# A change to a kernel

A Trainium2 kernel in raw Bass. Each change is traced through the code before it is run; then its result is given, and at the end why.

## The inputs

From the reference program:

~~~python
D_MODEL = 1024
BATCH = 1
SEQ = 512
DEPTH = 4
CHUNK = 64
N_MIXERS = 3
EPS = 1e-6
N_FOX = (DEPTH + 2) // 3
N_S5 = (DEPTH + 1) // 3
N_POOL = DEPTH // 3
FOX_HEADS = 16
FOX_HEAD_DIM = D_MODEL // FOX_HEADS
Q_BLOCK = 128
FOX_IN = 3 * D_MODEL + FOX_HEADS
FORGET_BIAS_CENTER = 3.0
S5_GROUP = 16
S5_GROUPS = D_MODEL // S5_GROUP
S5_STATE = 64
S5_DT_MIN = 1e-3
S5_DT_MAX = 1e-1
POOL_WINDOWS = (2, 4, 8, 16)
POOL_GROUPS = len(POOL_WINDOWS)
POOL_WIDTH = D_MODEL // POOL_GROUPS
D_FF = -(-8 * D_MODEL // (3 * 256)) * 256
F32 = jnp.float32
DEPTH_2 = 2
MLA_HEADS = 8
QK_NOPE_DIM = 64
QK_ROPE_DIM = 32
V_HEAD_DIM = 64
Q_LORA_RANK = 256
KV_LORA_RANK = 128
QK_HEAD_DIM = QK_NOPE_DIM + QK_ROPE_DIM
D_ATTN = MLA_HEADS * V_HEAD_DIM
ROPE_THETA = 10000.0
SSD_HEADS = 8
SSD_HEAD_DIM = 64
SSD_GROUPS = 2
SSD_STATE = 128
CONV_WIDTH = 4
CHUNK_2 = 128
D_SSD = SSD_HEADS * SSD_HEAD_DIM
D_CONV = D_SSD + 2 * SSD_GROUPS * SSD_STATE
D_MIX = D_ATTN + D_SSD
N_MOD = 6
def setup_inputs(seed=0):
    out = dict(first_inputs(seed))
    for name, value in second_inputs(seed + 1).items():
        if name != "x":
            out[name + "_2"] = value
    return out
def setup_inputs(seed=0):
    import zlib
    import numpy as np
    out = dict(_drawn_inputs(seed))
    spreads = {}
    factors = {'s5_a_re': 8.0,
     'pool_b': 8.0,
     'norm2_w_2': 2.722,
     'b_ada_2': 3.353,
     'q_a_norm_w_2': 8.0,
     'kv_a_norm_w_2': 8.0,
     'q_nope_norm_w_2': 8.0,
     'q_pe_norm_w_2': 8.0,
     'k_nope_norm_w_2': 8.0,
     'k_pe_norm_w_2': 8.0,
     'conv_b_2': 8.0,
     'd_skip_2': 3.04,
     'ssd_norm_w_2': 3.938}
    for name, (base, spread) in spreads.items():
        noise = np.random.default_rng([zlib.crc32(name.encode()), seed]).standard_normal(out[name].shape)
        drawn = base * np.exp(spread * noise) if base else spread * noise
        out[name] = __import__('jax').numpy.asarray(drawn.astype(out[name].dtype))
    for name, factor in factors.items():
        out[name] = (out[name] * factor).astype(out[name].dtype)
    return out
~~~

## The kernel

This version passes the check below. Parts that the changes do not touch are left out, as marked.

~~~python
import itertools
from contextlib import ExitStack, contextmanager
import numpy as np
import concourse.bass as bass
from concourse import mybir
F32 = mybir.dt.float32
F32R = mybir.dt.float32r
BF16 = mybir.dt.bfloat16
I32 = mybir.dt.int32
ALU = mybir.AluOpType
ACT = mybir.ActivationFunctionType
AX = mybir.AxisListType
P = 128
S = 512
ST = S // P
# ... lines 16 to 41 left out
        self.sem = sem
        self.done = 0
    def at(self, n):
        return n + self.done
SEMAPHORES = """
# ... lines 47 to 52 left out
    cb_ready acsT_ready xdtd_ready bt_ready2 st_ready am_ready decay_ready xdt_ready l_ready sc_ready
# ... lines 54 to 63 left out
        self.sem, self.base, self.k = sem, 0, 0
# ... lines 65 to 77 left out
    at, n = {}, 0
    for name, rows in (("mix", 32), ("ffn", 32), ("final", 8), ("s5_d", 8), ("pool_b", 8), ("pool_s", 8)):
        at[name] = n
# ... lines 81 to 83 left out
        at[name] = n
# ... lines 85 to 87 left out
        at[name] = n
# ... lines 89 to 114 left out
    at, n = {}, 0
    for k, v in parts.items():
        at[k] = (n, n + v.shape[1])
        n += v.shape[1]
    return at, np.concatenate(list(parts.values()), axis=1).astype(np.float32)
# ... lines 120 to 126 left out
class Machine:
# ... lines 128 to 135 left out
        def at(name, floats, shape, dt=F32):
            return nc.alloc_sbuf_tensor_at(name, shape, dt, offset=base + 4 * floats)
# ... lines 138 to 178 left out
        self.both = sb("both", [P, 4 * ST])
# ... lines 180 to 193 left out
        self.ps = ctx.enter_context(nc.psum_tensor("ps", [P, 8, S], F32))
# ... lines 195 to 197 left out
        self.sem = {name: c.sem for name, c in self.counts.items()}
# ... lines 199 to 211 left out
    def at(self, name, n):
        return n + self.counts[name].done
# ... lines 214 to 227 left out
    def keep_warm(self, bank, n):
        for _ in range(n):
            self.nc.tensor.matmul(self.ps[:, bank, :], self.identb[:], self.pastb[:].rearrange("p (a n) -> p a n", a=1).broadcast_to([P, ST, P]), start=True, stop=True)
# ... lines 231 to 297 left out
class Stats:
    def __init__(self, m, known=False):
        self.m, self.known = m, known
    def tensor(self, e):
# ... lines 302 to 305 left out
        if not self.known:
            last.then_inc(m.sem["sums_done"], 1)
            m.keep_warm(6, 3)
# ... lines 309 to 312 left out
        m.keep_warm(7, 15)
# ... lines 314 to 582 left out
        at = lambda tile, n, off=0: flat[:, tile * S + off:tile * S + off + n]
# ... lines 584 to 630 left out
        tr, mm, ps, ident = nc.tensor.transpose, nc.tensor.matmul, m.ps, m.c("ident")
# ... lines 632 to 724 left out
        act, ps = nc.scalar.activation, m.ps
# ... lines 726 to 792 left out
        sm, ps = self.sm, m.ps
# ... lines 794 to 964 left out
    before = after = None
# ... lines 966 to 1287 left out
class SplitDown(Split):
# ... lines 1289 to 1298 left out
    def tensor(self, e):
# ... lines 1300 to 1313 left out
        if self.last:
            m.keep_warm(6, 12)
# ... lines 1316 to 1474 left out
        out, at = m.ps[:, 2 + t % 2, 0:n], slice(t * P, n)
# ... lines 1476 to 1675 left out
        bank = m.ps[:, 2 + t % 2, :]
        mm(bank[:, 0:n], self.up.q(m, s)[:, t * P:n], self.up.k(m, s)[:, 0:n], start=True, stop=False)
        mm(bank[:, t * P:n], m.identb[:], m.futureb[:], start=False, stop=True).then_inc(m.sem["logits_ready"], 1)
class SplitProject(Split):
# ... lines 1680 to 1687 left out
    def tensor(self, e):
# ... lines 1689 to 1700 left out
        m.keep_warm(6, 20)
# ... lines 1702 to 1956 left out
        at = 0 if j == 0 else D_XBC + 256 * (j - 2) if j < 6 else D_ZI + 256 * (j - 6)
# ... lines 1958 to 2044 left out
            e.wait_ge(m.sem["rms_spread"], m.at("rms_spread", 2))
            for k in range(DK):
                last = stt(m.x[:, k, :], m.x[:, k, :], m.col("final", k), m.ps[:, 5, :], ALU.mult, ALU.mult)
            last.then_inc(m.sem["x_scaled"], 1)
            e.wait_ge(m.sem["x_scaled"], m.at("x_scaled", 1))
        self.ahead(e, 1, "vector")
        nc.vector.tensor_scalar(self.sp.y, m.ps[0:MR, 4, :], m.heads[0:MR, 2 * self.l:2 * self.l + 1], None, ALU.add).then_inc(m.sem["sp_y"], 1)
        self.ahead(e, 2, "vector")
        e.wait_ge(m.sem["sp_y"], m.at("sp_y", 1))
        self.sp.vector(e)
        self.ahead(e, 3, "vector")
        def normed(i):
            e.wait_ge(m.sem["lstd_ready"], m.at("lstd_ready", i + 1))
            m.dve(e, nc.vector.reciprocal(self.rs[i][:], self.rs[i][:]))
            for t in ((0, 1), (2,))[i]:
                col = m.col("q_a", 2 * self.l + t) if i == 0 else m.col("kv_a", self.l)
                last = stt(m.lat[:, t, :], m.lat[:, t, :], col, self.rs[i][:], ALU.mult, ALU.mult)
            m.dve(e, last)
        def conv(t):
            if t % 2 == 0:
                e.wait_ge(m.sem["quad_taken"], m.at("quad_taken", 3 + t // 2))
            w = lambda i: m.col("conv_w", (CONVW * self.l + i) * 8 + t)
            o = m.tile(29 + t)
            m.dve(e, nc.vector.tensor_scalar(o, self.pad[:, t, 0:S], w(0), None, ALU.mult))
            for i in range(1, CONVW):
                ins = stt(o, self.pad[:, t, i:i + S], w(i), o, ALU.mult, ALU.add)
                if i < CONVW - 1:
                    m.dve(e, ins)
            ins.then_inc(m.sem["conv_ready"], 1)
        normed(0)
        self.ahead(e, 4, "vector")
        conv(0)
        normed(1)
        self.ahead(e, 5, "vector")
        for t in range(1, 4):
            conv(t)
        self.ahead(e, 6, "vector")
        for t in range(4, 8):
            conv(t)
    def end(self):
        super().end()
        self.norm.end()
        self.sp.end()
        finish(self.m, quad_taken=8, conv_ready=8, pads_clear=1, wf_high=1, wf_low=1, lsq_ready=2, lsq_used=3, lstd_ready=2, x_scaled=self.l == 0)
class Ssd(Stage):
    def __init__(self, m, l):
        super().__init__(m)
        self.l = l
        at = m.tile
        self.adt, self.acs, self.cmask = m.sg[0:MR, 0, 0, :], m.sg[0:MR, 0, 1, :], m.sg[0:MR, 1, 0, :]
        self.dt = m.sg[0:MR, 1, 1, :]
        self.am = [at(20)[0:MR], m.rstd[0:MR, :]]
        self.btok = at(38, 2).rearrange("p g (c n) -> p g c n", c=ST)
        self.cb = [at(40), at(41)]
        self.eh, self.lh, self.sc, self.cth = [at(42), at(43)], [at(44), at(45)], [at(46), at(47)], [at(48), at(49)]
        self.st = [None, at(50), at(51), at(52)]
        self.xdt, self.xdtd = [at(t) for t in range(4)], [at(4 + t) for t in range(4)]
        self.z, self.y = (lambda t: at(16 + t)), (lambda t: at(8 + t))
        self.xs = lambda t: at(29 + t)
        self.bT = lambda g: at(33 + g)
        self.cT = lambda g: at(35 + g)
        sm = m.small
        self.dtT, self.acsT = sm[:, 0:32], sm[:, 32:64]
        self.nacs, self.dec, self.cd = sm[:, 64:96], sm[:, 96:128], sm[:, 128:160]
        self.na = sm[0:MR, 160:161]
    def tensor(self, e):
        m, nc = self.m, self.m.nc
        ident = m.c("ident")
        tr, mm = nc.tensor.transpose, nc.tensor.matmul
        ps = m.ps
        for g in range(2):
            for c in range(ST):
                cs = slice(c * P, (c + 1) * P)
                last = mm(ps[:, g, cs], self.bT(g)[:, cs], self.cT(g)[:, cs], start=True, stop=True)
            last.then_inc(m.sem["cb_done"], 1)
        for g in range(2):
            for c in range(ST):
                last = tr(ps[:, 2 + g, c * P:(c + 1) * P], self.bT(g)[:, c * P:(c + 1) * P], ident)
            last.then_inc(m.sem["bt_done"], 1)
        for c in range(ST):
# ... lines 2125 to 2130 stand in the diff
            for c in range(ST):
                last = tr(ps[:, 0, 32 * i + 8 * c:32 * i + 8 * c + 8], src[0:MH, c * P:(c + 1) * P], ident[0:MH, 0:MH])
        last.then_inc(m.sem["rows_turned"], 1)
# ... lines 2134 to 2139 stand in the diff
            if due(c - 1):
                e.wait_ge(m.sem["st_ready"], m.at("st_ready", c - 1))
            for g in range(2):
                last = mm(ps[:, 2 + c % 2, g * 256:(g + 1) * 256], self.btok[:, g, c, :], self.xdtd[c][:, g * 256:(g + 1) * 256], start=True, stop=True)
            last.then_inc(m.sem["st_done"], 1)
        def spread(h):
            b = 6 if h % 2 else 0
            e.wait_ge(m.sem["am_ready"], m.at("am_ready", h + 1))
            if h == 0:
                e.wait_ge(m.sem["decay_ready"], m.at("decay_ready", 1))
            if h == 1:
                e.wait_ge(m.sem["xdt_ready"], m.at("xdt_ready", ST))
            if due(h - 1):
                e.wait_ge(m.sem["l_ready"], m.at("l_ready", h - 1))
            mm(ps[:, b, :], m.ones[0:MH, :], self.am[h % 2][0:MH], start=True, stop=True).then_inc(m.sem["bc_ready"], 1)
            mm(ps[:, b + 1, :], m.ones[32:MR, :], self.am[h % 2][32:MR], start=True, stop=False)
            mm(ps[:, b + 1, :], m.identb[:], m.pastb[:].rearrange("p (a n) -> p a n", a=1).broadcast_to([P, ST, P]), start=False, stop=True).then_inc(m.sem["bm_ready"], 1)
        def out(h):
            bank = 4 + (h // 2) % 2
            e.wait_ge(m.sem["sc_ready"], m.at("sc_ready", h + 1))
            e.wait_ge(m.sem["cth_ready"], m.at("cth_ready", h + 1))
            e.wait_ge(m.sem["st_ready"], m.at("st_ready", ST - 1))
            if h == 0:
                e.wait_ge(m.sem["xdt_ready"], m.at("xdt_ready", ST))
            if due(h // 2 - 1):
                e.wait_ge(m.sem["y_gated"], m.at("y_gated", h // 2 - 1))
            r = 64 * (h % 2)
            for c in range(ST):
                cs, hs = slice(c * P, (c + 1) * P), slice(h * 64, (h + 1) * 64)
                last = mm(ps[r:r + 64, bank, cs], self.xdt[c][:, hs], self.sc[h % 2][:, cs], start=True, stop=c == 0)
                if c:
                    last = mm(ps[r:r + 64, bank, cs], self.st[c][:, hs], self.cth[h % 2][:, cs], start=False, stop=True)
            last.then_inc(m.sem["yh_done"], 1)
        spread(0)
        for h in range(MH):
            if h + 1 < MH:
# ... lines 2176 to 2184 stand in the diff
        act(self.na, m.heads[0:MR, 2 * self.l + 1:2 * self.l + 2], ACT.Exp).then_inc(m.sem["a_ready"], 1)
        for g in range(2):
            e.wait_ge(m.sem["cb_done"], m.at("cb_done", g + 1))
            act(self.cb[g], m.ps[:, g, :], ACT.Copy).then_inc(m.sem["cb_ready"], 1)
        for g in range(2):
            e.wait_ge(m.sem["bt_done"], m.at("bt_done", g + 1))
            act(self.btok[:, g], m.ps[:, 2 + g, :].rearrange("p (c n) -> p c n", c=ST), ACT.Copy).then_inc(m.sem["bt_ready2"], 1)
        e.wait_ge(m.sem["last_spread"], m.at("last_spread", 1))
        act(self.cd, m.ps[:, 1, 0:32], ACT.Exp).then_inc(m.sem["cd_ready"], 1)
        e.wait_ge(m.sem["dec_arg"], m.at("dec_arg", 1))
        act(self.dec, self.dec, ACT.Exp).then_inc(m.sem["decay_ready"], 1)
        for h in range(MH):
            b = 6 if h % 2 else 0
            e.wait_ge(m.sem["bc_ready"], m.at("bc_ready", h + 1))
            if due(h - 1):
                e.wait_ge(m.sem["cth_ready"], m.at("cth_ready", h - 1))
            act(self.eh[h % 2], m.ps[:, b, :], ACT.Exp).then_inc(m.sem["e_ready"], 1)
            e.wait_ge(m.sem["bm_ready"], m.at("bm_ready", h + 1))
            if due(h - 1):
                e.wait_ge(m.sem["sc_ready"], m.at("sc_ready", h - 1))
            for c in range(ST):
                last = act(self.lh[h % 2][:, c * P:(c + 1) * P], m.ps[:, b + 1, c * P:(c + 1) * P], ACT.Exp, bias=self.nacs[:, 8 * c + h:8 * c + h + 1])
            last.then_inc(m.sem["l_ready"], 1)
        for t in range(4):
            e.wait_ge(m.sem["y_gated"], m.at("y_gated", t + 1))
            if due(t - 1):
                e.wait_ge(m.sem["ysq_used"], m.at("ysq_used", t - 1))
            act(m.sq[:, t % 2, :], self.y(t), ACT.Square).then_inc(m.sem["ysq_ready"], 1)
            if t % 2:
                e.wait_ge(m.sem["ysq_used"], m.at("ysq_used", t + 1))
                act(self.eh[t // 2], m.ps[:, 2 + t // 2, :], ACT.Sqrt, bias=m.eps[:, 0:1], scale=1 / 256).then_inc(m.sem["ystd_ready"], 1)
    def gpsimd(self, e):
        m, nc = self.m, self.m.nc
        tt = nc.gpsimd.tensor_tensor
        for h in range(MH):
            g = h // 4
            e.wait_ge(m.sem["e_ready"], m.at("e_ready", h + 1))
            if due(h - 1):
                e.wait_ge(m.sem["yh_done"], m.at("yh_done", h - 1))
            tt(self.cth[h % 2], self.cT(g), self.eh[h % 2], ALU.mult).then_inc(m.sem["cth_ready"], 1)
    def vector(self, e):
        m, nc = self.m, self.m.nc
        tt, ts, stt = nc.vector.tensor_tensor, nc.vector.tensor_scalar, nc.vector.scalar_tensor_tensor
        do = lambda ins: m.dve(e, ins)
        e.wait_ge(m.sem["a_ready"], m.at("a_ready", 1))
        do(nc.vector.memset(self.cmask, 1.0))
        do(nc.vector.memset(self.cmask.rearrange("p (c n) -> p c n", c=ST)[:, :, 0:1], 0.0))
        do(ts(self.na, self.na, -1.0, None, ALU.mult))
        do(ts(self.adt, self.dt, self.na, None, ALU.mult))
        nc.vector.tensor_tensor_scan(self.acs, self.cmask, self.adt, 0.0, ALU.mult, ALU.add).then_inc(m.sem["acs_ready"], 1)
        e.wait_ge(m.sem["rows_turned"], m.at("rows_turned", 1))
        nc.vector.tensor_copy(m.small[:, 0:64], m.ps[:, 0, 0:64]).then_inc(m.sem["acsT_ready"], 1)
        e.wait_ge(m.sem["acsT_ready"], m.at("acsT_ready", 1))
        do(ts(self.nacs, self.acsT, -1.0, None, ALU.mult))
        e.wait_ge(m.sem["cd_ready"], m.at("cd_ready", 1))
        tt(self.dec, m.ps[:, 1, 0:32], self.acsT, ALU.subtract).then_inc(m.sem["dec_arg"], 1)
        wide = lambda a: a.rearrange("p (h a) -> p h a", a=1).broadcast_to([P, MH, 64])
        three = lambda a: a.rearrange("p (h n) -> p h n", h=MH)
        def am(h):
            if due(h - 1):
                e.wait_ge(m.sem["bm_ready"], m.at("bm_ready", h - 1))
            ts(self.am[h % 2], self.acs, m.c("sel")[0:MR, h:h + 1], -1.0, ALU.mult, ALU.mult).then_inc(m.sem["am_ready"], 1)
        am(0)
        am(1)
        for c in range(ST):
            e.wait_ge(m.sem["xt_done"], m.at("xt_done", c + 1))
            tt(three(self.xdt[c]), three(m.ps[:, 4 + c, :]), wide(self.dtT[:, 8 * c:8 * c + 8]), ALU.mult).then_inc(m.sem["xdt_ready"], 1)
        e.wait_ge(m.sem["decay_ready"], m.at("decay_ready", 1))
        e.wait_ge(m.sem["xdt_ready"], m.at("xdt_ready", ST))
        for c in range(ST - 1):
            tt(three(self.xdtd[c]), three(self.xdt[c]), wide(self.dec[:, 8 * c:8 * c + 8]), ALU.mult).then_inc(m.sem["xdtd_ready"], 1)
        for c in range(ST - 1):
            e.wait_ge(m.sem["st_done"], m.at("st_done", c + 1))
            bank = m.ps[:, 2 + c % 2, :]
            if c == 0:
                nc.vector.tensor_copy(self.st[1], bank).then_inc(m.sem["st_ready"], 1)
            else:
                e.wait_ge(m.sem["st_ready"], m.at("st_ready", c))
                do(tt(three(self.st[c + 1]), three(self.st[c]), wide(self.cd[:, 8 * c:8 * c + 8]), ALU.mult))
                tt(self.st[c + 1], self.st[c + 1], bank, ALU.add).then_inc(m.sem["st_ready"], 1)
        def gate(t):
            e.wait_ge(m.sem["yh_done"], m.at("yh_done", 2 * t + 2))
            y = self.y(t)
            do(stt(y, self.xs(t), m.dskip[:, 4 * self.l + t:4 * self.l + t + 1], m.ps[:, 4 + t % 2, :], ALU.mult, ALU.add))
            tt(y, y, self.z(t), ALU.mult).then_inc(m.sem["y_gated"], 1)
        for h in range(MH):
            e.wait_ge(m.sem["l_ready"], m.at("l_ready", h + 1))
            if due(h - 1):
                e.wait_ge(m.sem["yh_done"], m.at("yh_done", h - 1))
            tt(self.sc[h % 2], self.lh[h % 2], self.cb[h // 4], ALU.mult).then_inc(m.sem["sc_ready"], 1)
            if h + 2 < MH:
                am(h + 2)
            if h % 2 == 0 and h:
                gate(h // 2 - 1)
        gate(3)
        for g in range(2):
            e.wait_ge(m.sem["ystd_ready"], m.at("ystd_ready", g + 1))
            do(nc.vector.reciprocal(self.eh[g], self.eh[g]))
            for t in (2 * g, 2 * g + 1):
                last = stt(self.z(t), self.y(t), m.col("ssd_n", 4 * self.l + t), self.eh[g], ALU.mult, ALU.mult)
        do(last)
    def end(self):
        finish(self.m, cb_done=2, bt_done=2, xt_done=ST, acs_ready=1, cb_ready=2, rows_turned=1, acsT_ready=1, last_spread=1,
               xdtd_ready=ST - 1, bt_ready2=2, st_ready=ST - 1, st_done=ST - 1, am_ready=MH, decay_ready=1, xdt_ready=ST, l_ready=MH,
               bc_ready=MH, bm_ready=MH, sc_ready=MH, cth_ready=MH, y_gated=4, yh_done=MH, ysq_ready=4, ysq_used=4,
               a_ready=1, cd_ready=1, dec_arg=1, e_ready=MH, ystd_ready=2)
class LatentUp(Stage):
    n = 2
    N = len(LATENT_TILES)
    def __init__(self, m, l):
        super().__init__(m)
        self.l = l
        self.raw = [m.lat[:, 3, :]] + [m.tile(37 + n) for n in range(1, self.N)]
        self.pe, self.turned = [m.tile(48 + i) for i in range(3)], [m.tile(51 + i) for i in range(3)]
        self.tok_v = m.tile(20, 4)
        self.packed = m.arena[:, 51 * S:54 * S]
    @staticmethod
    def q(m, h):
        return m.tile(h)[0:QH]
    @staticmethod
    def k(m, h):
        return m.tile(8 + h)[0:QH]
    def load(self, j, slot):
        d = self.m.d
        if j == 0:
            return [(slot[:, 0:1536].rearrange("p (k n) -> p k n", k=2), d["w_q_up_2"][self.l].rearrange("(k p) n -> p k n", p=P))]
        src = d["w_kv_up_2"][self.l].rearrange("p (h n) -> p h n", h=MH)
        return [(slot[:, 512 * i:512 * i + 512].rearrange("p (h n) -> p h n", h=MH), src[:, :, NOPE * i:NOPE * i + NOPE]) for i in range(2)]
    def gather(self, n):
        r, w = LATENT_TILES[n]
        a = 30 - r if w == NOPE else 62 + 28 - r
        return self.m.c("gather")[:, a:a + 32]
    def square(self, n):
        return self.m.sg[:, n // 2 % 2, n % 2, :]
    def tensor(self, e):
        m, nc = self.m, self.m.nc
        mm, ps = nc.tensor.matmul, m.ps
        nope, pe = (self.packed[:, a:b].rearrange("p (k n) -> p k n", k=2) for a, b in ((0, 1024), (1024, 1536)))
        wk, wv = (m.w[(self.c0 + 1) % 2][:, 512 * i:512 * i + 512] for i in range(2))
# ... lines 2324 to 2329 stand in the diff
            if n == 4:
                self.landed(e, 1, (self.c0 + 1) % 2)
            if n >= 5:
                e.wait_ge(m.sem["raw_taken"], m.at("raw_taken", n - 4))
            out = ps[:, n % 4, :]
            if n < 3:
                for k in range(2):
                    last = mm(out, pe[:, k, P * n - P:P * n], m.lat[:, k, :], start=k == 0, stop=k == 1)
            else:
                i = (n - 3) // 2
                if n % 2:
                    for k in range(2):
                        last = mm(out, nope[:, k, P * i:P * i + P], m.lat[:, k, :], start=k == 0, stop=k == 1)
                else:
                    last = mm(out, wk[:, P * i:P * i + P], m.lat[:, 2, :], start=True, stop=True)
            last.then_inc(m.sem["raw_ready"], 1)
            if n >= 3:
                stats(n - 3)
        for n in range(self.N - 3, self.N):
            stats(n)
        for t in range(ST):
            if t >= 2:
                e.wait_ge(m.sem["lv_taken"], m.at("lv_taken", t - 1))
            last = mm(ps[:, 4 + t % 2, :], m.lat[:, 2, t * P:(t + 1) * P], wv, start=True, stop=True)
# ... lines 2354 to 2359 stand in the diff
            if i == 0:
                e.wait_ge(m.sem["lv_taken"], m.at("lv_taken", ST))
            if i == 2:
                e.wait_ge(m.sem["rot_taken"], m.at("rot_taken", 1))
            mm(ps[:, 4 + i % 2, :], m.c("rot"), self.pe[i], start=True, stop=True).then_inc(m.sem["rot_done"], 1)
        for n in range(self.N):
            if n < 4:
                e.wait_ge(m.sem["raw_taken"], m.at("raw_taken", self.N - 1))
            else:
                e.wait_ge(m.sem["normed"], m.at("normed", n - 3))
# ... lines 2370 to 2375 stand in the diff
        for n in range(self.N):
            if n:
                e.wait_ge(m.sem["raw_ready"], m.at("raw_ready", n))
            if n >= 4:
                e.wait_ge(m.sem["isq_used"], m.at("isq_used", n - 3))
            act(self.square(n), m.ps[:, n % 4, :] if n else self.raw[0], ACT.Square).then_inc(m.sem["isq_ready"], 1)
        e.wait_ge(m.sem["isq_used"], m.at("isq_used", self.N))
        act(m.std[0:32, :], m.ps[0:32, 6, :], ACT.Sqrt, bias=m.eps[0:32, 0:1]).then_inc(m.sem["stat_std"], 1)
        for t in range(2):
            e.wait_ge(m.sem["lv_done"], m.at("lv_done", t + 1))
            act(self.tok_v[:, t, :], m.ps[:, 4 + t % 2, :], ACT.Copy).then_inc(m.sem["lv_taken"], 1)
        e.wait_ge(m.sem["stat_inv"], m.at("stat_inv", 1))
        act(m.stat2[0:32, :], m.std[0:32, :], ACT.Copy).then_inc(m.sem["stat_high"], 1)
        for t in range(2, 4):
            if t < ST - 1:
                e.wait_ge(m.sem["lv_done"], m.at("lv_done", t + 1))
            else:
                e.wait_ge(m.chunk_done, self.c0 + 2)
            act(self.tok_v[:, t, :], m.ps[:, 4 + t % 2, :], ACT.Copy).then_inc(m.sem["lv_taken"], 1)
        e.wait_ge(m.sem["key_turned"], m.at("key_turned", 1))
        for h in range(MH):
            last = act(self.k(m, h)[NOPE:QH, :], self.pe[0][0:ROPE, :], ACT.Copy)
        m.acts(e, last)
    def gpsimd(self, e):
        m, nc = self.m, self.m.nc
        self.landed(e, 0, self.c0 % 2)
        src = m.w[self.c0 % 2][:, 0:1536].rearrange("p (a n) -> p a n", a=2 * MH)
        nc.gpsimd.tensor_copy(self.packed[:, 1024:1536].rearrange("p (a n) -> p a n", a=2 * MH), src[:, :, NOPE:QH]).then_inc(m.sem["packed"], 1)
        nc.gpsimd.tensor_copy(self.packed[:, 0:1024].rearrange("p (a n) -> p a n", a=2 * MH), src[:, :, 0:NOPE]).then_inc(m.sem["packed"], 1)
        for i in range(3):
            e.wait_ge(m.sem["rot_done"], m.at("rot_done", i + 1))
            nc.gpsimd.tensor_tensor(self.pe[i], self.pe[i], m.rope[:, 0, :], ALU.mult).then_inc(m.sem["cos_done"], 1)
    def vector(self, e):
        m, nc = self.m, self.m.nc
        tt, stt = nc.vector.tensor_tensor, nc.vector.scalar_tensor_tensor
        for n in range(1, self.N):
            e.wait_ge(m.sem["isq_ready"], m.at("isq_ready", n + 1))
            nc.vector.tensor_copy(self.raw[n], m.ps[:, n % 4, :]).then_inc(m.sem["raw_taken"], 1)
        e.wait_ge(m.sem["stat_std"], m.at("stat_std", 1))
        nc.vector.reciprocal(m.std[0:32, :], m.std[0:32, :]).then_inc(m.sem["stat_inv"], 1)
        e.wait_ge(m.sem["stat_high"], m.at("stat_high", 1))
        nc.vector.tensor_tensor(m.stat2[32:64, :], m.std[0:32, :], m.stat2[0:32, :].bitcast(F32), ALU.subtract).then_inc(m.sem["stat_ready"], 1)
        e.wait_ge(m.sem["raw_taken"], m.at("raw_taken", self.N - 1))
        def turn(i):
            e.wait_ge(m.sem["rot_done"], m.at("rot_done", i + 1))
            tt(self.turned[i], m.rope[:, 1, :], m.ps[:, 4 + i % 2, :], ALU.mult).then_inc(m.sem["rot_taken"], 1)
        def add(i):
            e.wait_ge(m.sem["rot_taken"], m.at("rot_taken", i + 1))
            e.wait_ge(m.sem["cos_done"], m.at("cos_done", i + 1))
            if i == 0:
                tt(self.pe[0], self.pe[0], self.turned[0], ALU.add).then_inc(m.sem["key_turned"], 1)
                return
            for r in range(4):
                rows = slice(ROPE * r, ROPE * r + ROPE)
                last = tt(self.q(m, 4 * (i - 1) + r)[NOPE:QH, :], self.pe[i][rows, :], self.turned[i][rows, :], ALU.add)
            return last
        for n in range(self.N):
            e.wait_ge(m.sem["stat_spread"], m.at("stat_spread", n + 1))
            bank = m.ps[:, n % 4, :]
            if n < 3:
                stt(self.pe[n], self.raw[n], m.col("qp" if n else "kp", self.l), bank, ALU.mult, ALU.mult).then_inc(m.sem["normed"], 1)
                continue
            i, key = (n - 3) // 2, (n - 3) % 2
            w = m.col("kn" if key else "qn", self.l)
            for r in range(2):
                rows = slice(NOPE * r, NOPE * r + NOPE)
                out = (self.k if key else self.q)(m, 2 * i + r)[0:NOPE, :]
                last = stt(out, self.raw[n][rows, :], w[rows, :], bank[rows, :], ALU.mult, ALU.mult)
            last.then_inc(m.sem["normed"], 1)
            if 4 <= n < 7:
                turn(n - 4)
            if 7 <= n < 10:
                add(n - 7)
        e.wait_ge(m.sem["normed"], m.at("normed", self.N))
    def end(self):
        n = self.N
        finish(self.m, raw_taken=n - 1, raw_ready=n - 1, isq_ready=n, isq_used=n, lv_taken=ST, lv_done=ST - 1, stat_ready=1, stat_inv=1, stat_high=1,
               stat_std=1, normed=n, stat_spread=n, rot_taken=3, rot_done=3, cos_done=3, key_turned=1, packed=2)
class TwoStats:
    def __init__(self, m):
        self.m = m
    def tensor(self, e):
# ... lines 2458 to 2463 left out
        m.keep_warm(6, 8)
# ... lines 2465 to 2469 left out
        m.keep_warm(7, 12)
# ... lines 2471 to 2569 left out
        a.after, b.before = b, a
# ... lines 2571 to 2602 left out
        att.after, proj.before = proj, att
# ... lines 2604 to 2630 left out
~~~

## The check

Each version is built for the chip and then run in the instruction-level simulator with its race detector on. The run must end, and the outputs must be finite and agree with the reference within bounds. A version can fail by a data race, a semaphore race, a deadlock, NaN or inf, wrong values, a read of memory that it has not written, or a refusal by the build. The simulator fills memory that was never written with NaN and refuses most reads of bytes that still belong to an earlier tile. The race detector takes semaphore waits and drains, with what follows from them, as order. Queue order serves between TensorE's matmuls and transposes, except in the row-tile case below; on another engine it does not order a compute instruction's write after an earlier compute instruction's read, whatever the distance. It also counts as data races, when nothing orders them, two engines on one PSUM bank and 32-partition quadrant, reads included; two matmuls from different row tiles of one tiling mode into one bank and quadrant; and two Pool instructions in which different Q7 cores both read or both write the same 16 partitions, the cores being counted from each operand's start partition. A wait on an engine's compute instruction covers its earlier compute instructions. Most reads of SBUF or PSUM bytes last written under another tensor's name are refused, padding included.

## Change 1, to the kernel above

~~~diff
--- before.py
+++ after.py
@@ -2125,6 +2125,7 @@
             for t in range(4):
                 last = tr(ps[:, 4 + c, t * P:(t + 1) * P], self.xs(t)[:, c * P:(c + 1) * P], ident)
             last.then_inc(m.sem["xt_done"], 1)
+        m.keep_warm(7, 6)
         e.wait_ge(m.sem["acs_ready"], m.at("acs_ready", 1))
         e.wait_ge(m.sem["cb_ready"], m.at("cb_ready", 1))
         for i, src in enumerate((self.dt, self.acs)):
@@ -2134,6 +2135,7 @@
         e.wait_ge(m.sem["acsT_ready"], m.at("acsT_ready", 1))
         e.wait_ge(m.sem["cb_ready"], m.at("cb_ready", 2))
         mm(ps[:, 1, 0:32], m.c("last"), self.acsT, start=True, stop=True).then_inc(m.sem["last_spread"], 1)
+        m.keep_warm(7, 14)
         for c in range(ST - 1):
             e.wait_ge(m.sem["xdtd_ready"], m.at("xdtd_ready", c + 1))
             e.wait_ge(m.sem["bt_ready2"], m.at("bt_ready2", 2))
@@ -2176,9 +2178,12 @@
                 spread(h + 1)
             out(h)
         for t in range(4):
+            if t > 1:
+                m.keep_warm(7, 4)
             e.wait_ge(m.sem["ysq_ready"], m.at("ysq_ready", t + 1))
             last = mm(ps[:, 2 + t // 2, :], m.ones[:], m.sq[:, t % 2, :], start=t % 2 == 0, stop=t % 2 == 1)
             last.then_inc(m.sem["ysq_used"], 1)
+        m.keep_warm(7, 20)
     def scalar(self, e):
         m, nc = self.m, self.m.nc
         act = nc.scalar.activation
@@ -2324,6 +2329,7 @@
         def stats(n):
             e.wait_ge(m.sem["isq_ready"], m.at("isq_ready", n + 1))
             mm(ps[0:32, 6, :], self.gather(n), self.square(n), start=n == 0, stop=n == self.N - 1).then_inc(m.sem["isq_used"], 1)
+        m.keep_warm(7, 20)
         for n in range(1, self.N):
             if n == 1 or n == 3:
                 e.wait_ge(m.sem["packed"], m.at("packed", 1 + n // 3))
@@ -2354,6 +2360,7 @@
             if t < ST - 1:
                 last.then_inc(m.sem["lv_done"], 1)
         last.then_inc(m.chunk_done, 2)
+        m.keep_warm(7, 12)
         e.wait_ge(m.sem["stat_ready"], m.at("stat_ready", 1))
         def rotate(i):
             e.wait_ge(m.sem["normed"], m.at("normed", i + 1))
@@ -2370,6 +2377,9 @@
             mm(ps[:, n % 4, :], m.spread[:, n * P:(n + 1) * P], m.stat2[0:64, :], start=True, stop=True).then_inc(m.sem["stat_spread"], 1)
             if 3 <= n < 6:
                 rotate(n - 3)
+            if n >= 6:
+                m.keep_warm(7, 2)
+        m.keep_warm(7, 30)
     def scalar(self, e):
         m, nc = self.m, self.m.nc
         act = nc.scalar.activation
~~~

### Trace

1. The hunks, in diff order. Every one adds `m.keep_warm(bank, n)`, which issues n matmuls into `self.ps[:, bank, :]` with `start=True, stop=True`, over 512 fp32 columns on 128 partitions. No hunk adds a wait or an increment.
 - Ssd.tensor, after the `xt_done` loop: bank 7, 6 matmuls.
 - Ssd.tensor, after the `last_spread` matmul: bank 7, 14 matmuls.
 - Ssd.tensor tail: bank 7, 4 matmuls before t = 2 and t = 3, then 20 after the loop.
 - LatentUp.tensor: bank 7, 20 before the raw loop, 12 after the `chunk_done` increment, 2 per trip for n >= 6, and 30 at the end.

2. Operands. `keep_warm` uses `m.identb` and the broadcast `m.pastb`, the pair that `spread` in Ssd already multiplies into `ps[:, b + 1, :]`. The output is one whole bank in PSUM, 2 KiB per partition, which TensorE may write. Legality closes.

3. First Ssd hunk. What does bank 7 hold there? The loop before it runs `tr(ps[:, 4 + c, t * P:(t + 1) * P], ...)` for c = 0..3:
 - c = 0 fills bank 4 and xt_done becomes 1.
 - c = 1 fills bank 5 and xt_done becomes 2.
 - c = 3 fills bank 7 and xt_done becomes 4.

 The reader is VectorE: `tt(three(self.xdt[c]), three(m.ps[:, 4 + c, :]), ...)` after `xt_done` reaches c + 1. At c = 3 it reads bank 7. So bank 7 is live from the transposes until the fourth `xdt_ready`.

4. Is that VectorE read ordered with the 6 new matmuls? VectorE earlier waits for `rows_turned`, incremented by the last `tr` into bank 0. That transpose comes after the 6 in TensorE's program, and matmuls complete in program order, so the wait covers them. They finish before the read and are no race with it. Their effect is on the data: `start=True` overwrites all 512 columns, so the transposed xs of token chunk 3 are gone and xdt[3] is built from ident times the mask. That is a certain value fault.

5. Second hunk, 14 matmuls into bank 7 after `last_spread`. TensorE's waits before them are `acsT_ready` 1 and `cb_ready` 2. The VectorE program is: copy to `m.small` (acsT_ready), nacs, wait `cd_ready`, `dec_arg`, am(0), am(1), xdt[0], xdt[1], xdt[2], xdt[3]. So `acsT_ready` 1 precedes the bank 7 read and says nothing about it. `cb_ready` is from ScalarE, whose work there does not depend on xdt.

6. Does VectorE know in the other direction that the 14 are done? Its newest knowledge of TensorE before xdt[3] comes through `cd_ready`, which ScalarE raises after `last_spread` 1. The `last_spread` matmul is issued before the 14, so its completion does not cover them. `xt_done` 4 is older still. The first later TensorE signal is `st_done` (or `bc_ready`), waited on after the xdt loop. Neither direction is ordered.

7. Is there a wait on `xdt_ready` before the 14? TensorE reads it only in `spread` at h == 1 and `out` at h == 0, both later; `xdtd_ready` is waited just after the 14. In the former code those waits kept the first bank 7 write, `spread(1)` with b = 6 and b + 1 = 7, behind the VectorE read. The new matmuls sit ahead of them. The result is a TensorE write and a VectorE read of one bank, all four quadrants, with nothing between them. The Trainium skill's PSUM page calls this pairing a PSUM_COLLISION on hardware, and the detector counts it.

8. Ssd tail. Bank 7 was last written by spread(7) and read by ScalarE for `l_ready` 8. VectorE waits for `l_ready` 8 before raising `sc_ready` 8, and `out(7)` waits for `sc_ready` 8. The keep_warm calls at t = 2, t = 3 and the end follow it. The sums use banks 2 and 3. This closes.

9. LatentUp. Raw outputs use banks n % 4, the lv and rotation outputs use 4 and 5, and stats use bank 6. No printed line of the stage reads bank 7, so the 12, the pairs and the 30 meet no reader inside it. Whether the preceding stage still reads bank 7 when the first 20 begin is in omitted lines. The next stage's use is omitted too.

10. Counts. No new matmul increments a semaphore, so every `finish` total stands, and no wait is added, so no cycle arises.

11. Weighing. Two faults stand: the overwritten xs chunk in bank 7 (wrong xdt[3], seen only in the comparison or through its magnitude) and the unordered bank 7 access between the 14 matmuls and the VectorE read at c = 3. The latter is missing order on any schedule and is met during the run, before outputs are compared. The forecast is a data race on PSUM bank 7.

Verdict before the run: it fails with a data race (chance of passing: 2 in 100).

### Result

The version failed with a data race.

~~~text
PsumBankConflict: PSUM bank conflict (core 0): DVE READ(ps) and the earlier PE WRITE(ps) both use PSUM bank 7, partitions 0-31, and nothing orders them: the earlier instruction is PE instruction #10803 and engine DVE is only synchronized with PE instructions through #10789.
Prior Instruction I-17507 :  PE Matmult out=[dt.float32@ps_set+3584:[[4096, 128], [1, 512]]] in=[dt.bfloat16@pastb_set:[[128, 128], [0, 4], [1, 128]], dt.bfloat16@identb_set:[[128, 128], [1, 128]]] start_tensor_calc=True stop_tensor_calc=True tile_size=(128, 128) tile_position=(0, 0) 
Current Instruction I-17807 : DVE TensorTensor wait:S[xt_done]>=4 out=[dt.float32@arena_set+1536:[[35840, 128], [1, 512]]] in=[dt.float32@ps_set+3584:[[4096, 128], [1, 512]], dt.float32@small_set+24:[[512, 128], [1, 8], [0, 64]]] op=AluOpType.mult  update:S[xdt_ready]++1
~~~

## Why change 1 failed

Another version passed the same check. Against the failing version:

~~~diff
--- before.py
+++ after.py
@@ -2125,7 +2125,6 @@
             for t in range(4):
                 last = tr(ps[:, 4 + c, t * P:(t + 1) * P], self.xs(t)[:, c * P:(c + 1) * P], ident)
             last.then_inc(m.sem["xt_done"], 1)
-        m.keep_warm(7, 6)
         e.wait_ge(m.sem["acs_ready"], m.at("acs_ready", 1))
         e.wait_ge(m.sem["cb_ready"], m.at("cb_ready", 1))
         for i, src in enumerate((self.dt, self.acs)):
@@ -2135,7 +2134,8 @@
         e.wait_ge(m.sem["acsT_ready"], m.at("acsT_ready", 1))
         e.wait_ge(m.sem["cb_ready"], m.at("cb_ready", 2))
         mm(ps[:, 1, 0:32], m.c("last"), self.acsT, start=True, stop=True).then_inc(m.sem["last_spread"], 1)
-        m.keep_warm(7, 14)
+        e.wait_ge(m.sem["xdt_ready"], m.at("xdt_ready", ST))
+        m.keep_warm(7, 10)
         for c in range(ST - 1):
             e.wait_ge(m.sem["xdtd_ready"], m.at("xdtd_ready", c + 1))
             e.wait_ge(m.sem["bt_ready2"], m.at("bt_ready2", 2))
~~~

The reported access is the last trip of VectorE's loop, `tt(three(self.xdt[c]), three(m.ps[:, 4 + c, :]), ...)`, with c = 3 and `wait:S[xt_done]>=4`. It reads bank 7. The PE write is a matmul of `m.keep_warm(7, 14)`, placed after the `last_spread` matmul.

Before the read, VectorE's newest knowledge of TensorE comes through `cd_ready`, which ScalarE raises after `last_spread`. The message says DVE is synchronized through #10789 and conflicts with #10803. The difference is 14, so the numbers fit `last_spread` at #10789 and the fourteenth warming matmul at #10803. In the other direction, TensorE had waited in this stage only for `acs_ready`, `cb_ready` and `acsT_ready`, none of which covers the `xdt` loop.

The repair's `e.wait_ge(m.sem["xdt_ready"], m.at("xdt_ready", ST))` before `m.keep_warm(7, 10)` makes all four reads finish first. That is a cure: no `xdt` instruction depends on a TensorE signal raised after that point. The count of 10 is not what removes the race.

The deciding rule is in the check's text and the message: two engines on one bank and quadrant need an order. The Trainium skill's PSUM page says that such an overlap raises `PSUM_COLLISION` and that colliding reads mostly return wrong data. A chip would be harmed too (not run): even without overlap in time, an early warming matmul overwrites the transposed chunk.

The trace in hindsight. The forecast was right. Steps 5 to 7 decided it: no `xdt_ready` wait before the 14 matmuls, and VectorE's knowledge ending at `last_spread`, which the message's #10789 and #10803 bear out. Step 6 has a slip: "(or `bc_ready`)"; VectorE never waits for `bc_ready`, and the first later signal it waits for is `st_done`.

The second fault, step 4's ordered overwrite of bank 7 by the 6 matmuls, stands in the code, but no run shows its values. The passing version has it no longer, since `m.keep_warm(7, 6)` is gone. Step 9 left the stages around LatentUp open on omitted lines. The message does not settle that, but the passing version keeps all the LatentUp warming matmuls and passed.

To carry over. When filler matmuls are added into a PSUM bank, find the bank's last pending reader and check that its completion follows from the waits and drains that TensorE has passed before them, directly or through another engine's wait, as with `sc_ready` 8 in the Ssd tail. Then check separately that the bank's data is dead, because an ordered overwrite destroys values without a race.
